# Hybrid transformer block with modulated norms, two feed-forwards, attention and convolution

A Trainium2 kernel in Tile, and a series of changes to it. Each change is traced through the code, then its result is given.

The kernel runs a feed-forward, a mixer of attention and gated convolution, and a second feed-forward over 512 tokens, each behind a norm whose scale and shift come from a conditioning vector. The large matrix products split both operands into a high and a low F32R part, and `mm3` accumulates three of the part products in PSUM. In each feed-forward the first two of the 22 column tiles are direct products. The other 20 use seven half-size products over 2 x 2 blocks, whose operands are the normalized chunks in `pairs`, their differences in `tsums` and the weights and weight sums built in `prep`. Large operands share the `NBLOCK` slots of tag `block`, many other tiles rotate through section pools, and Tile derives the semaphores between the DMA queues and the engines.

## The inputs

The reference program's inputs, by name, type and shape:

~~~text
x: float32 [1, 512, 1024]
c: float32 [1, 1024]
positions: int32 [1, 512]
w_ada: float32 [1, 1024, 9216]
b_ada: float32 [1, 9216]
norm_w: float32 [1, 3, 1024]
ffn_w13: float32 [1, 2, 1024, 5632]
ffn_w2: float32 [1, 2, 2816, 1024]
w_in: float32 [1, 1024, 4000]
q_a_norm: float32 [1, 256]
w_uq: float32 [1, 256, 768]
kv_a_norm: float32 [1, 128]
w_ukv: float32 [1, 128, 1024]
q_norm_nope: float32 [1, 64]
k_norm_nope: float32 [1, 64]
q_norm_rope: float32 [1, 32]
k_norm_rope: float32 [1, 32]
conv_w: float32 [1, 3, 512]
w_branch: float32 [1, 2, 512, 1024]
w_out: float32 [1, 1024, 1024]
~~~

## The kernel

This version passes the check below. Parts that the changes do not touch are left out, as marked.

~~~python
from contextlib import ExitStack
import concourse.bass as bass
import concourse.tile as tile
from concourse import mybir
from concourse._compat import with_exitstack
from concourse.masks import make_identity
F32 = mybir.dt.float32
F32R = mybir.dt.float32r
BF16 = mybir.dt.bfloat16
I32 = mybir.dt.int32
AF = mybir.ActivationFunctionType
ALU = mybir.AluOpType
AX = mybir.AxisListType
P = 128
T = 512
D = 1024
KD = D // P
NB = T // P
FF = 2816
NF = FF // P
H = 8
DN = 64
DR = 32
DH = DN + DR
DV = 64
RQ = 256
RKV = 128
CW = 512
CPROJ = RQ + RKV + DR
EPS = 1e-6
SCALE = float(DH) ** -0.5
WMAX = 1024
NBLOCK = 17
BUFS = {"ffn": {"slot": 5, "wide": 10, "sum": 4}, "mixer": {"slot": 11, "slot2": 4, "wr": 4, "wh": 4, "wl": 4}}
WSUB = 512
FIRST = (2, 2)
HALF = T // 2
PHASES = (((0, 6), (6, 14), (14, 22)), ((0, 8), (8, 16), (16, 22)))
PRODUCTS = (("Z3", "T3", 1, 0), ("G1", "B11", 0, 0), ("U2", "T4", 1, 1), ("Z1", "t1", 0, 1),
            ("Z2", "T2", 1, 0), ("G2", "B21", 0, 0), ("Z4", "B22", 0, 1))
OPERANDS = {"B11": (0, 0), "B12": (0, 1), "B21": (0, 2), "B22": (0, 3), "t1": (1, 0), "T3": (1, 1), "T2": (1, 2), "T4": (1, 3)}
PACK0 = (0, 8, 80, 104)
PACK1 = (0, RQ + RKV, 396, 428, 460, 476, 477, 478)
FILL = (4, (1, 1, 1, 0), (2, 1, 1, 1), (3, 2, 3, 3))
@with_exitstack
def tile_hybrid_block(ctx, tc, xT, pack0, pack1, pos, ada01, ada, w13f0, w13f1, w13a, w13b, w2, w_c, w_cg, w_uq, w_ukv,
                      w_br, w_out, out):
    nc = tc.nc
    const = ctx.enter_context(tc.tile_pool(name="const", bufs=1))
    act = ctx.enter_context(tc.tile_pool(name="act", bufs=1))
    tmp = ctx.enter_context(tc.tile_pool(name="tmp", bufs=2))
    psum = ctx.enter_context(tc.tile_pool(name="psum", bufs=1, space=bass.MemoryType.PSUM))
    dram = ctx.enter_context(tc.tile_pool(name="dram", bufs=1, space=bass.MemoryType.DRAM))
    def mm(name):
        return psum.tile([P, T], F32, tag="mm", name=name, bufs=3)
    def aux(name):
        return psum.tile([P, T], F32, tag="aux", name=name, bufs=5)
    def block(name, dt=F32):
        return act.tile([P, 4 * T], dt, tag="block", name=name, bufs=NBLOCK)
    section = {}
    def enter(kind):
        if section:
            section["ctx"].close()
        section["ctx"] = ctx.enter_context(ExitStack())
        section["kind"] = kind
        section["pool"] = section["ctx"].enter_context(tc.tile_pool(name=kind + str(section.setdefault("n", 0)), bufs=1, reuse_waits="tile"))
        section["n"] += 1
    def short(tag, n, name, dt=F32):
        return section["pool"].tile([P, n], dt, tag=tag, name=name, bufs=BUFS[section["kind"]][tag])
    def slot(name, dt=F32):
        return short("slot", T, name, dt)
    def slot2(name, dt=F32):
        return short("slot2", T, name, dt)
    def wide(name, dt=F32):
        return short("wide", WMAX, name, dt)
    enter("ffn")
    def halved(t):
        return t[:, :T], t[:, T:]
    def cols(pair, c0, n):
        return tuple(t[:, c0 : c0 + n] for t in pair)
    def split_to(hi, lo, src):
        nc.scalar.copy(out=hi, in_=src)
        nc.vector.tensor_tensor(out=lo, in0=src, in1=hi.bitcast(F32), op=ALU.subtract)
    def raw_load(src, n, name):
        raw = wide(f"wr_{name}") if section["kind"] == "ffn" else short("wr", WMAX, f"wr_{name}")
        nc.sync.dma_start(out=raw[:, :n], in_=src)
        return raw
    def weights(src, n, name):
        raw = raw_load(src, n, name)
        parts = []
        for c0 in range(0, n, WSUB):
            m = min(WSUB, n - c0)
            hi = short("wh", WSUB, f"wh_{name}_{c0}", F32R)
            lo = short("wl", WSUB, f"wl_{name}_{c0}", F32R)
            split_to(hi[:, :m], lo[:, :m], raw[:, c0 : c0 + m])
            parts.append((hi, lo))
        return lambda i: cols(parts[i * P // WSUB], i * P % WSUB, P)
    def mm3(ps, a, b, first, last, parts=False):
        nc.tensor.matmul(ps, a[0], b[0], start=first, stop=False, skip_group_check=parts)
        nc.tensor.matmul(ps, a[0], b[1], start=False, stop=False, skip_group_check=parts)
        nc.tensor.matmul(ps, a[1], b[0], start=False, stop=last, skip_group_check=parts)
    pk0 = const.tile([P, PACK0[-1]], F32, name="pk0")
    nc.sync.dma_start(out=pk0, in_=pack0)
    c_sb, bada_sb, nw_sb = (pk0[:, i:j] for i, j in zip(PACK0, PACK0[1:]))
    x_in = [block(f"x_in{g}") for g in range(2)]
    x = [x_in[k // 4][:, (k % 4) * T : (k % 4 + 1) * T] for k in range(KD)]
    w01 = [block(f"ada01_{j}") for j in range(2)]
    for k in range(KD):
        nc.sync.dma_start(out=x[k], in_=xT[k])
    nc.sync.dma_start(out=w01[0], in_=ada01[0])
    nc.sync.dma_start(out=w01[1], in_=ada01[1])
    pk1 = const.tile([P, PACK1[-1]], F32, name="pk1")
    pos_i = const.tile([P, NB], I32, name="pos_i")
    cnw, cw_sb, wqr_sb, wkr_sb, invf, wq96, wk96 = (pk1[:, i:j] for i, j in zip(PACK1, PACK1[1:]))
    ones_c = const.tile([P, 2], F32, name="ones_c")
    nc.vector.memset(ones_c, 1.0)
    ones_m = const.tile([P, P], F32, name="ones_m")
    nc.vector.memset(ones_m, 1.0)
    mhalf = const.tile([P, 24], F32, name="mhalf")
    nc.vector.memset(mhalf, -0.5)
    ident = const.tile([P, P], F32, name="ident")
    make_identity(nc, ident)
    identb = const.tile([P, P], BF16, name="identb")
    make_identity(nc, identb)
    negm = const.tile([P, P], BF16, name="negm")
# ... lines 126 to 128 left out
    c_act = const.tile([P, KD], F32, name="c_act")
    nc.scalar.activation(out=c_act, in_=c_sb, func=AF.Silu)
    mod = const.tile([P, 72], F32, name="mod")
    def mod_col(v, j, n=1):
        return mod[:, 8 * v + j : 8 * v + j + n]
    def ada_finish(v, j, n, ps):
        s, which = divmod(v, 3)
        b = bada_sb[:, 8 * v + j : 8 * v + j + n]
        m = mod_col(v, j, n)
        nc.vector.tensor_tensor(out=m, in0=ps, in1=b, op=ALU.add)
        if which == 1:
            nc.vector.scalar_tensor_tensor(out=m, in0=m, scalar=1.0, in1=nw_sb[:, 8 * s + j : 8 * s + j + n],
                                           op0=ALU.add, op1=ALU.mult)
        elif which == 2:
            nc.vector.tensor_scalar(out=m, in0=m, scalar1=0.5, scalar2=None, op0=ALU.mult)
    def scale_add(acc, src, k, first):
        c = c_act[:, k : k + 1]
        if first:
            nc.vector.tensor_scalar(out=acc, in0=src, scalar1=c, scalar2=None, op0=ALU.mult)
        else:
            nc.vector.scalar_tensor_tensor(out=acc, in0=src, scalar=c, in1=acc, op0=ALU.mult, op1=ALU.add)
    def ada_first(j):
# ... lines 151 to 164 left out
        for i, t in enumerate(pr):
            ks = slice(KD - np_ + 4 * i, min(KD, KD - np_ + 4 * i + 4))
            n = ks.stop - ks.start
            if j and i == 0:
                for a in range(n):
                    nc.scalar.activation(out=t[:, a], in_=w[:, ks.start + a, 0, :], func=AF.Copy,
                                         scale=c_act[:, ks.start + a : ks.start + a + 1])
            else:
                nc.gpsimd.tensor_tensor(out=t[:, :n], in0=w[:, ks, 0, :], op=ALU.mult,
                                        in1=c_act[:, ks].unsqueeze(2).to_broadcast([P, n, P]))
        if j:
            nc.gpsimd.tensor_tensor(out=pr[0], in0=pr[0], in1=pr[1], op=ALU.add)
        for n in (2, 1)[: 2 if j else 1]:
            nc.gpsimd.tensor_tensor(out=pr[0][:, :n], in0=pr[0][:, :n], in1=pr[0][:, n : 2 * n], op=ALU.add)
        sums = [[(pr[0][:, i, :], ones_c[:, 0:1]) for i in range(n)], []]
        for i, (v, ks) in enumerate(chains):
            if ks:
                sums[v].append((acc[:, i * P : (i + 1) * P], ones_c[:, 0:1]))
        left = [range(n0, KD - np_), range(nd, KD)]
        for v in (1, 0):
            ops = [(w[:, k, v, :], c_act[:, k : k + 1]) for k in left[v]] + sums[v]
            for i, (lhs, col) in enumerate(ops):
                nc.tensor.matmul(ps[:, v : v + 1], lhs, col, start=i == 0, stop=i == len(ops) - 1)
        for v in (1, 0):
            ada_finish(v, j, 1, ps[:, v : v + 1])
    ada_acc = {}
    def ada_unit(v, k):
        raw = raw_load(ada[v - 2, k // 2][:, k % 2], D, f"ada_{v}_{k}")
        if k == 0:
            if section["kind"] == "ffn":
                both = wide(f"ada_acc{v}")
                ada_acc[v] = [both[:, i * T : (i + 1) * T] for i in range(2)]
            else:
                ada_acc[v] = [slot(f"ada_acc{v}_{i}") for i in range(2)]
        for i in range(2):
            scale_add(ada_acc[v][i], raw[:, i * T : (i + 1) * T], k, k == 0)
        if k < KD - 1:
            return
        cs = tmp.tile([P, KD], F32, tag="ada_c", name=f"ada_c{v}")
        for i in range(2):
            pt = aux(f"ps_ada{v}_{i}")
            for j in range(4):
                nc.tensor.transpose(pt[:, j * P : (j + 1) * P], ada_acc[v][i][:, j * P : (j + 1) * P], ident)
            nc.vector.tensor_reduce(out=cs[:, 4 * i : 4 * i + 4], in_=pt.rearrange("p (j t) -> p j t", t=P), op=ALU.add, axis=AX.X)
        ada_finish(v, 0, KD, cs)
    ada_todo = [(v, k) for v in range(2, 9) for k in range(KD)]
    def ada_step(n):
        for _ in range(min(n, len(ada_todo))):
            ada_unit(*ada_todo.pop(0))
    def chunks(tiles):
        return [tiles[k // 4][:, (k % 4) * T : (k % 4 + 1) * T] for k in range(KD)]
    class Norm:
        def __init__(self, sub, tiles):
            self.sub, self.acc, self.steps = sub, None, iter(())
            self.tiles = tiles
            self.h, self.pairs, self.tsums = [], [], []
        @property
        def x(self):
            return chunks(self.tiles)
        def add(self, k, c0=0, n=T):
            sq = slot(f"sq{self.sub}_{k}_{c0}")
            nc.scalar.activation(out=sq[:, c0 : c0 + n], in_=self.x[k][:, c0 : c0 + n], func=AF.Square)
            if k == 0:
                self.acc = act.tile([P, T], F32, tag="nacc", name=f"nacc{self.sub}", bufs=1)
                nc.vector.tensor_copy(out=self.acc, in_=sq)
            else:
                a = self.acc[:, c0 : c0 + n]
                nc.vector.tensor_tensor(out=a, in0=a, in1=sq[:, c0 : c0 + n], op=ALU.add)
        def rstd(self, b0, nb):
            s = f"{self.sub}_{b0}"
            ps = aux(f"ps_ss{s}")
            for b in range(nb):
                nc.tensor.matmul(ps[:, b : b + 1], self.acc[:, (b0 + b) * P : (b0 + b + 1) * P], ones_c[:, 0:1],
                                 start=True, stop=True)
            v = tmp.tile([P, NB], F32, tag="nv", name=f"nv{s}")
            nc.vector.tensor_scalar(out=v[:, :nb], in0=ps[:, :nb], scalar1=1.0 / D, scalar2=EPS, op0=ALU.mult, op1=ALU.add)
            self.r = tmp.tile([P, NB], F32, tag="nr", name=f"nr{s}")
            nc.gpsimd.tensor_tensor(out=self.r[:, :nb], in0=v[:, :nb], in1=mhalf[:, :nb], op=ALU.pow)
        def spread(self, b0, nb):
            s = f"{self.sub}_{b0}"
            dg = slot(f"dg{s}")
            d3 = dg[:, : nb * P].rearrange("p (b t) -> p b t", t=P)
            nc.vector.tensor_tensor(out=d3, in0=ident.unsqueeze(1).to_broadcast([P, nb, P]),
                                    in1=self.r[:, :nb].unsqueeze(2).to_broadcast([P, nb, P]), op=ALU.mult)
            rb = aux(f"rb{s}")
            nc.tensor.matmul(rb[:, : nb * P], ones_m, dg[:, : nb * P], start=True, stop=True)
            return rb
        def chunk(self, k, rb, c0=0, n=T):
            if len(self.h) == k:
                if k % 2 == 0:
                    self.pairs.append(block(f"h{self.sub}_{k}", F32R))
                b, o = self.pairs[-1], k % 2 * T
                self.h.append((b[:, o : o + T], b[:, 2 * T + o : 3 * T + o]))
            hi, lo = cols(self.h[k], c0, n)
            g, sh = mod_col(3 * self.sub + 1, k), mod_col(3 * self.sub, k)
            x = self.x[k][:, c0 : c0 + n]
            if self.sub == 1:
                t = slot(f"ht{self.sub}_{k}_{c0}")[:, :n]
                nc.vector.scalar_tensor_tensor(out=t, in0=x, scalar=g, in1=rb[:, :n], op0=ALU.mult, op1=ALU.mult)
                nc.scalar.activation(out=hi, in_=t, func=AF.Identity, bias=sh)
                nc.vector.scalar_tensor_tensor(out=lo, in0=t, scalar=sh, in1=hi.bitcast(F32), op0=ALU.add, op1=ALU.subtract)
                return
            nc.vector.scalar_tensor_tensor(out=x, in0=x, scalar=g, in1=rb[:, :n], op0=ALU.mult, op1=ALU.mult)
            nc.scalar.activation(out=hi, in_=x, func=AF.Identity, bias=sh)
            nc.scalar.activation(out=x, in_=x, func=AF.Identity, bias=sh)
            nc.vector.tensor_tensor(out=lo, in0=x, in1=hi.bitcast(F32), op=ALU.subtract)
        def sums(self, i):
            h = self.raw(i)
            q = h.rearrange("p (q n) -> p q n", n=HALF)
            t = wide(f"T{self.sub}_{i}")
            t4 = t.rearrange("p (q n) -> p q n", n=HALF)
            nc.vector.tensor_tensor(out=t4[:, 0:2], in0=q[:, 0:2], in1=q[:, 1:4:2], op=ALU.subtract)
            nc.vector.tensor_tensor(out=t4[:, 2], in0=t4[:, 0], in1=q[:, 3], op=ALU.add)
            nc.vector.tensor_tensor(out=t4[:, 3], in0=q[:, 2], in1=t4[:, 2], op=ALU.subtract)
            b = block(f"T{self.sub}_{i}", F32R)
            split_to(b[:, :WMAX], b[:, WMAX:], t)
            self.tsums.append(b)
        def raw(self, i):
            return self.tiles[i // 2][:, i % 2 * WMAX : (i % 2 + 1) * WMAX]
        def operand(self, name, i):
            which, q = OPERANDS[name]
            b = (self.pairs, self.tsums)[which][i]
            return tuple(b[:, z * WMAX + q * HALF : z * WMAX + (q + 1) * HALF] for z in range(2))
        def prepare(self, b0, nb):
            self.rstd(b0, nb)
            yield
            rb = self.spread(b0, nb)
            for k in range(KD):
                self.chunk(k, rb, b0 * P, nb * P)
                yield
    class Residual:
        def __init__(self, i, prev, v_gate, dst):
            self.i, self.prev, self.v, self.dst = i, prev, v_gate, dst
            self.xin, self.part, self.tiles = {}, {}, [None, None]
        def room(self):
            self.tiles[:] = [block(f"x{self.i}_{g}") for g in range(2)]
            self.x = chunks(self.tiles)
        def fetch(self, m):
            if section["kind"] == "ffn":
                self.xin[m], self.part[m] = halved(wide(f"xin{self.i}_{m}"))
            else:
                self.xin[m] = slot2(f"xin{self.i}_{m}")
            nc.sync.dma_start(out=self.xin[m], in_=self.prev[m])
        def put(self, m, ps, c0=0, n=T):
            o = self.x[m][:, c0 : c0 + n]
            nc.vector.scalar_tensor_tensor(out=o, in0=ps, scalar=mod_col(self.v, m), in1=self.xin[m][:, c0 : c0 + n],
                                           op0=ALU.mult, op1=ALU.add)
            nc.sync.dma_start(out=self.dst[m][:, c0 : c0 + n], in_=o)
    def stream(units):
        w = [units[0][0]()]
        yield
        for i, (_, emit) in enumerate(units):
            if i + 1 < len(units):
                w.append(units[i + 1][0]())
            yield from emit(w[i])
    def whole(name, src, n, rhs, done):
        def emit(w):
            ps = mm(f"p_{name}")
            for k in range(n):
                mm3(ps, w(k), rhs[k], k == 0, k == n - 1)
                if k % 4 == 3:
                    if k == n - 1:
                        done(ps)
                        ada_step(1)
                    yield
        return (lambda: weights(src, n * P, name), emit)
    def out_rows(name, src, groups, rhs, res, norm, pace, keep=False):
        n_last = len(pace) // len(groups)
        jobs = [(m, 0, T) for m in range(KD - n_last)]
        jobs += [(m, c0, c0 + T // 2) for c0 in (0, T // 2) for m in range(KD - n_last, KD)]
        pace = iter(pace)
        kept = {}
        def unit(m, c0, c1, u):
            c, n = groups[u]
            def emit(w):
# ... lines 340 to 355 left out
            def load():
                if c0 == u == 0:
                    res.fetch(m)
                w = src(m)[:, c * P : (c + n) * P]
                if not keep or m < KD - n_last:
                    return weights(w, n * P, f"{name}{m}_{c0}_{u}")
                if c0 == 0:
                    b = block(f"{name}{m}", F32R)
                    kept[m] = b[:, : n * P], b[:, n * P : 2 * n * P]
                    split_to(*kept[m], raw_load(w, n * P, f"{name}{m}"))
                return lambda i: cols(kept[m], i * P, P)
            return (load, emit)
        return [unit(*j, u) for j in jobs for u in range(len(groups))]
    def drain(steps):
        for _ in steps:
            pass
    def run(jobs):
        w = {}
        drain(jobs[0][0](w))
        for i, (_, body) in enumerate(jobs):
            after = {}
            steps = jobs[i + 1][0](after) if i + 1 < len(jobs) else iter(())
            for _ in body(w):
                next(steps, None)
            drain(steps)
            w = after
    def split_wide(w, src, names, name):
        n = src.shape[1]
        if n <= T:
            hl = wide(f"{name}_hl", F32R)
            hi, lo = hl[:, :n], hl[:, T : T + n]
        else:
            hi, lo = wide(f"{name}_h", F32R)[:, :n], wide(f"{name}_l", F32R)[:, :n]
        split_to(hi, lo, src)
        m = n // len(names)
        for i, q in enumerate(names):
            w[q] = cols((hi, lo), i * m, m)
    def ffn(i, norm, spans, chunk, res, next_norm, pace):
        a_pieces = {}
        ab = []
        yd = [dram.tile([KD, P, T], F32, name=f"yd{i}_{z}") for z in range(2)]
        def evac(f, gate, up):
            if f % 2 == 0:
                ab.append(block(f"a{i}_{f}", F32R))
            o = (f % 2) * 2 * T
            hl = ab[-1][:, o : o + T], ab[-1][:, o + T : o + 2 * T]
            av = slot(f"av{i}_{f}")
            nc.scalar.activation(out=av, in_=gate, func=AF.Silu)
            nc.vector.tensor_tensor(out=av, in0=av, in1=up, op=ALU.mult)
            split_to(*hl, av)
            a_pieces[f] = hl
        first = FIRST[i]
        nt = 2 * first
        wf = []
        wb = []
        def first_weights(k):
            n = T * 4 // (nt * P)
            if k % n == 0:
                wb.append((block(f"wfh{i}_{k}", F32R), block(f"wfl{i}_{k}", F32R)))
            wf.append(cols(wb[-1], (k % n) * nt * P, nt * P))
            raw = raw_load((w13f0, w13f1)[i][k], nt * P, f"wf{i}_{k}")[:, : nt * P]
            split_to(*wf[k], raw)
        def pair_job(f):
            src = (w13a, w13b)[i][f - first]
            name = f"{i}_{f}"
            def prep(w):
                sa, sb = block(f"sa{name}"), block(f"sb{name}")
                nc.sync.dma_start(out=sa[:, T : 3 * T], in_=src[:, : 2 * T])
                nc.sync.dma_start(out=sb[:, T : 3 * T], in_=src[:, 2 * T :])
                a, b = (s.rearrange("p (q n) -> p q n", n=T) for s in (sa, sb))
                nc.vector.tensor_tensor(out=a[:, 0:4:3], in0=a[:, 1:3], in1=b[:, 2:3].to_broadcast([P, 2, T]), op=ALU.add)
                split_wide(w, sa[:, : 2 * T], ("Z3", "G1"), f"w0_{name}")
                yield
                nc.vector.tensor_tensor(out=b[:, 0], in0=a[:, 3], in1=a[:, 1], op=ALU.add)
                split_wide(w, sa[:, 2 * T :], ("U2", "Z1"), f"w1_{name}")
                yield
                nc.vector.tensor_tensor(out=b[:, 3], in0=b[:, 0], in1=b[:, 1], op=ALU.add)
                split_wide(w, sb[:, : 2 * T], ("Z2", "G2"), f"w2_{name}")
                yield
                split_wide(w, sb[:, 3 * T :], ("Z4",), f"w3_{name}")
            def body(w):
                banks = mm(f"g{name}"), aux(f"u{name}")
                gate, up = banks
                halves = [[t[:, :HALF], t[:, HALF:]] for t in banks]
                def product(j):
                    wn, bn, bank, half = PRODUCTS[j]
                    for c in range(KD // 2):
                        mm3(halves[bank][half], cols(w[wn], c * P, P), norm.operand(bn, c), j < 2 and c == 0, c == KD // 2 - 1, True)
                product(0)
                s = short("sum", 3 * HALF, f"s{name}")
                nc.scalar.copy(out=s[:, T:], in_=halves[1][0])
                product(1)
                yield
                product(2)
# ... lines 450 to 452 left out
                product(4)
                u = short("sum", 3 * HALF, f"u{name}")
                y = slot(f"y{name}")[:, :HALF]
                nc.vector.tensor_tensor(out=y, in0=halves[1][0], in1=s[:, :HALF], op=ALU.subtract)
                nc.vector.tensor_tensor(out=u[:, HALF:].rearrange("p (q n) -> p q n", n=HALF),
                                        in0=y.unsqueeze(1).to_broadcast([P, 2, HALF]),
                                        in1=s[:, HALF:].rearrange("p (q n) -> p q n", n=HALF), op=ALU.subtract)
                nc.vector.tensor_tensor(out=u[:, :HALF], in0=halves[1][1], in1=y, op=ALU.add)
                product(5)
                yield
                product(6)
                nc.vector.tensor_tensor(out=halves[0][1], in0=halves[0][1], in1=u[:, T:], op=ALU.subtract)
                evac(f, gate, u[:, :T])
                yield
            return prep, body
        def down_job(phase, m, c0, c1, n_last):
            f0, f1 = PHASES[i][phase]
            n = f1 - f0
            final = phase == len(PHASES[i]) - 1
            name = f"d{i}_{phase}_{m}_{c0}"
            def prep(w):
                if c0 == 0 and m == 0 and final:
                    res.room()
                if c0 == 0 and final:
                    res.fetch(m)
                    part[m] = res.part[m]
                elif c0 == 0 and phase:
                    part[m] = slot(f"y{name}")
                if c0 == 0 and phase:
                    nc.sync.dma_start(out=part[m], in_=yd[(phase - 1) % 2][m])
                if c0 == 0 and final:
                    nc.vector.scalar_tensor_tensor(out=res.xin[m], in0=part[m], scalar=mod_col(res.v, m), in1=res.xin[m],
                                                   op0=ALU.mult, op1=ALU.add)
                src = w2[i, m][:, f0 * P : f1 * P]
                if m < KD - n_last:
                    split_wide(w, raw_load(src, n * P, name)[:, : n * P], ("w",), name)
                elif c0 == 0:
                    b = block(name, F32R)
                    kept[m] = b[:, : n * P], b[:, WMAX : WMAX + n * P]
                    split_to(*kept[m], raw_load(src, n * P, name)[:, : n * P])
                yield
            def body(w):
                ps = mm(name)
                wt = w.get("w") or kept[m]
                if c0 and next_norm is not None:
                    for _ in range(next(pace_of)):
                        next(next_norm.steps, None)
                for k in range(n):
                    for h0 in range(c0, c1, HALF):
                        mm3(ps[:, h0 : h0 + HALF], cols(wt, k * P, P), cols(a_pieces[f0 + k], h0, HALF),
                            k == 0 and h0 == c0, k == n - 1 and h0 == c1 - HALF)
                    if k == n // 2:
                        yield
                if not final:
                    y = part[m] if phase else slot(f"y{name}")
                    if phase:
                        nc.vector.tensor_tensor(out=y, in0=ps, in1=y, op=ALU.add)
                    else:
                        nc.scalar.copy(out=y, in_=ps)
                    nc.sync.dma_start(out=yd[phase % 2][m], in_=y)
                    if i == 0:
                        ada_step(2 if m % 2 == phase % 2 else 1)
                else:
                    res.put(m, ps[:, c0:c1], c0, c1 - c0)
                    if next_norm is not None:
                        next_norm.add(m, c0, c1 - c0)
                        if m == KD - 1:
                            drain(next_norm.steps)
                            next_norm.steps = next_norm.prepare(c0 // P, (c1 - c0) // P)
                yield
            return prep, body
        part, kept = {}, {}
        pace_of = iter(pace)
        jobs = []
        for p, (f0, f1) in enumerate(PHASES[i]):
            jobs += [pair_job(f) for f in range(max(f0, first), f1)]
            n_last = len(pace) if p == len(PHASES[i]) - 1 else 0
            jobs += [down_job(p, m, 0, T, n_last) for m in range(KD - n_last)]
            jobs += [down_job(p, m, c0, c0 + HALF, n_last) for c0 in (0, HALF) for m in range(KD - n_last, KD)]
        ps = [(aux if t < 2 else mm)(f"pf{i}_{t}") for t in range(nt)]
        for c0, c1 in spans:
            for k in range(KD):
                if len(wf) < KD:
                    first_weights(k)
                chunk(c0, k)
                for t in range(nt):
                    for h0 in range(c0, c1, HALF):
                        mm3(ps[t][:, h0 : h0 + HALF], cols(wf[k], t * P, P), cols(norm.h[k], h0, HALF),
                            k == 0 and h0 == c0, k == KD - 1 and h0 == c1 - HALF)
        for k in range(KD // 2):
            norm.sums(k)
        for f in range(first):
            evac(f, ps[2 * f], ps[2 * f + 1])
        if i == 0:
            nc.sync.dma_start(out=pk1, in_=pack1)
            nc.sync.dma_start(out=pos_i, in_=pos)
            rope_tables()
        run(jobs)
    rope_tab = {}
    def rope_tables():
        nc.vector.tensor_scalar(out=wq96, in0=wq96, scalar1=SCALE, scalar2=None, op0=ALU.mult)
        rope_tmp = block("rope_tmp")
        def rope_tile(i):
            return rope_tmp[:, 64 * i : 64 * i + 64].rearrange("p (b f) -> p b f", f=16)
# ... lines 557 to 561 left out
        TWO_PI = 6.283185307179586
        C1, C2 = 6.28125, 0.0019340515136718750
        C3 = TWO_PI - C1 - C2
        MAGIC = 12582912.0
# ... lines 566 to 581 left out
        for nm, w in (("q", wqr_sb), ("k", wkr_sb)):
            for fn in ("cos", "sin"):
                tb = const.tile([P, NB, DR], F32, name=f"rt_{nm}{fn}")
# ... lines 585 to 594 left out
    def first_chunk(c0, k):
        if k + 1 < KD:
            ada_first(k + 1)
        n0.chunk(k, rb0)
    x1d = dram.tile([KD, P, T], F32, name="x1d")
    x2d = dram.tile([KD, P, T], F32, name="x2d")
# ... lines 601 to 612 left out
    kr_raw = act.tile([P, NB, DR], F32, name="kr_raw")
    cst = act.tile([P, NB, 4], F32, name="cst")
    crs = act.tile([P, NB, 4], F32, name="crs")
    cT_hl = []
    def room():
        for t in wuq:
            yield t[:, 2 * 768 : 2 * 768 + 3 * P]
        t = block("cT", F32R)
        for i in range(5):
            yield cols((t,), i * 3 * P, 3 * P)[0]
        yield slot("cTl3", F32R)[:, : 3 * P]
# ... lines 624 to 644 left out
    def latent_transposed(b):
        cn = lat[b]
        pt = aux(f"pcT{b}")
        for j in range(3):
            nc.tensor.transpose(pt[:, j * P : (j + 1) * P], cn[:, j * P : (j + 1) * P], ident)
        hl = tuple(next(cT_room) for z in "hl")
        split_to(*hl, pt[:, : 3 * P])
        cT_hl.append(hl)
    wukv_b = block("wukv", F32R)
    wukv = wukv_b[:, :1024], wukv_b[:, 1024:]
    def qkv_weights():
        for k in range(2):
            raw = raw_load(w_uq[k], 768, f"wuq{k}")
            split_to(*cols(wuq, k * 768, 768), raw[:, :768])
        split_to(*wukv, raw_load(w_ukv, 1024, "wukv"))
    vb = block("vh", F32R), block("vl", F32R)
    kT = [tuple(block(f"kT{z}{g}", F32R) for z in "hl") for g in range(2)]
    oad = dram.tile([4, P, T], F32, name="oad")
    qT = {}
    qkv_ps = {}
    def qkv_products(b):
# ... lines 666 to 674 left out
        rs = tmp.tile([P, 24], F32, tag="qrs", name=f"qrs{b}")
        st = tmp.tile([P, 24], F32, tag="qst", name=f"qst{b}")
# ... lines 677 to 684 left out
    def qkv_transposed(b):
        pqn, pqr, pkn, rs = qkv_ps[b]
        q_s, k_s = ([slot(f"{nm}s{b}_{g}")[:, : 4 * DH].rearrange("p (h d) -> p h d", d=DH) for g in range(2)] for nm in "qk")
        def bc(i, h0, nh, d):
            return rs[:, i * 8 + h0 : i * 8 + h0 + nh].unsqueeze(2).to_broadcast([P, nh, d])
        for g in range(2):
# ... lines 691 to 721 left out
    class Bank:
        def __init__(self, b, g, h0, nh):
            self.b, self.g, self.h0, self.nh, self.n, self.s = b, g, h0, nh, (b + 1) * P, f"{b}_{g}_{h0}"
        def softmax(self):
# ... lines 726 to 735 left out
            nmax = tmp.tile([P, 4], F32, tag="nmax", name=f"nmax{s}", bufs=4)
# ... lines 737 to 740 left out
            sm = tmp.tile([P, 4], F32, tag="sm", name=f"sm{s}", bufs=4)
# ... lines 742 to 744 left out
            ri = tmp.tile([P, 4], F32, tag="ri", name=f"ri{s}", bufs=4)
# ... lines 746 to 750 left out
        def transpose(self):
            pt = aux(f"pt{self.s}")
            m = self.nh * self.n
            for j in range(m // P):
                nc.tensor.transpose(pt[:, j * P : (j + 1) * P], self.p_sb[:, j * P : (j + 1) * P], ident)
            self.pT = tuple(slot(f"pT{z}{self.s}", F32R) for z in "hl")
            split_to(*cols(self.pT, 0, m), pt[:, :m])
# ... lines 758 to 773 left out
    def gate(g, m, rhs, done):
        y = []
        def tanh(pg):
            y.append(slot2(f"gs{g}_{m}"))
            nc.scalar.activation(out=y[0], in_=pg, func=AF.Tanh, scale=0.5)
        def times(py):
            nc.vector.scalar_tensor_tensor(out=y[0], in0=y[0], scalar=1.0, in1=py, op0=ALU.add, op1=ALU.mult)
            done(m, y[0])
        return [whole(f"gate{g}_{m}", w_cg[12 + 8 * g + m], KD, n1.h, tanh),
                whole(f"br{g}_{m}", w_br[m][:, 4 * g * P : 4 * (g + 1) * P], 4, rhs, times)]
# ... lines 784 to 787 left out
        def copy(ps):
            t.append(slot2(f"xv_sb{j}"))
            nc.scalar.copy(out=t[0], in_=ps)
        def taps(ps):
            u = slot2(f"u{j}")
            nc.vector.tensor_tensor(out=u, in0=t[0], in1=ps, op=ALU.mult)
            t.append(slot2(f"ct{j}"))
            nc.vector.tensor_scalar(out=t[1], in0=u, scalar1=cw_sb[:, 3 * j + 2 : 3 * j + 3], scalar2=None, op0=ALU.mult)
            for tap in (1, 2):
                nc.vector.scalar_tensor_tensor(out=t[1][:, tap:], in0=u[:, : T - tap],
                                               scalar=cw_sb[:, 3 * j + 2 - tap : 3 * j + 3 - tap],
                                               in1=t[1][:, tap:], op0=ALU.mult, op1=ALU.add)
        def times(ps):
            nc.vector.tensor_tensor(out=t[1], in0=t[1], in1=ps, op=ALU.mult)
            split_to(*oc[j], t[1])
        return [(f"{nm}{j}", w_cg[u + j], f) for nm, u, f in (("xv", 0, copy), ("gc", 8, taps), ("gb", 4, times))]
    ycd = dram.tile([KD, P, T], F32, name="ycd")
    def keep(m, y):
        nc.sync.dma_start(out=ycd[m], in_=y)
    def in_halves(x_part, g_part):
        (name_x, src_x, done_x), (name_g, src_g, done_g) = x_part, g_part
        w, ps = [None, None], [None, None]
        def part(i, c0, c1):
            for k in range(KD):
                mm3(ps[i][:, c0:c1], w[i](k), cols(n1.h[k], c0, c1 - c0), k == 0, k == KD - 1)
                if k % 4 == 3:
                    if c0 and k == KD - 1:
                        (done_x, done_g)[i](ps[i])
                    if c0 or k == KD - 1:
                        yield
        def emit_x(wx):
            w[0], ps[0] = wx, mm(f"p_{name_x}")
            yield from part(0, 0, T // 2)
        def emit_g(wg):
            w[1], ps[1] = wg, mm(f"p_{name_g}")
            yield from part(1, 0, T // 2)
            yield from part(0, T // 2, T)
            yield from part(1, T // 2, T)
# ... lines 826 to 829 left out
    def fill(n):
        for _ in range(n):
            next(under, None)
# ... lines 833 to 876 left out
    def merge(m, y):
        yc = slot2(f"yc{m}")
        nc.sync.dma_start(out=yc, in_=ycd[m])
        nc.vector.tensor_tensor(out=y, in0=y, in1=yc, op=ALU.add)
        if m % 2 == 0:
            mb.append(block(f"mg{m}", F32R))
        z = (m % 2) * 2 * T
        mg[m] = mb[-1][:, z : z + T], mb[-1][:, z + T : z + 2 * T]
        split_to(*mg[m], y)
# ... lines 886 to 889 left out
    units = [u for m in range(KD) for u in gate(0, m, oas, merge)]
    units += out_rows("wo", lambda m: w_out[m], [(0, KD)], mg, r2, n2, (1, 1, 3), True)
    drain(stream(units))
    enter("ffn")
    def second_chunk(c0, k):
        for _ in range((0, 0, 1, 2, 2, 2, 2, 2)[k] if c0 == 0 else 0):
            next(n2.steps, None)
    r3 = Residual(3, x2d, 8, out)
    ffn(1, n2, ((0, HALF), (HALF, T)), second_chunk, r3, None, (0,))
_OUT = (KD, P, T)
def _layouts(i):
    import numpy as np
    def a(name):
        return np.asarray(i[name])
    def cols(v, n):
        return v.reshape(n, P).T
    def kmajor(w, n):
        k = w.shape[0] // P
        return w.reshape(k, P, n, P).transpose(2, 1, 0, 3).reshape(n, P, k * P)
    w_in = a("w_in")[0]
    c0 = CPROJ
    conv_in, gates = w_in[:, c0 : c0 + 3 * CW], w_in[:, c0 + 3 * CW :]
    uq = a("w_uq")[0].reshape(2, P, H, DH)
    ukv = a("w_ukv")[0].reshape(P, H, DN + DV)
    w13 = a("ffn_w13")[0].reshape(2, KD, P, 2, NF, P)
    def pairs(j, f0, f1):
        return w13[j][..., f0:f1, :].transpose(0, 1, 3, 2, 4).reshape(KD, P, 2 * (f1 - f0) * P)
    def tiles(j, f0):
        w = w13[j][..., f0:, :].reshape(4, 2, P, 2, NF - f0, P).transpose(4, 2, 3, 1, 0, 5)
        return np.stack([w[:, :, g, z] for g, z in ((0, 0), (1, 1), (0, 1), (1, 0))], axis=2).reshape(NF - f0, P, 2 * D)
    def rows(v):
        return np.broadcast_to(v, (P, v.size))
    def head(v):
        return np.concatenate([v, np.ones(P - DN, v.dtype)])[:, None]
    inv_freq = np.float32(1.0) / (np.float32(10000.0) ** (np.arange(0, DR, 2, dtype=np.float32) / np.float32(DR)))
    w_ada = a("w_ada")[0].reshape(KD, P, 9, D)
    d = {
        "xT": a("x")[0].T.reshape(KD, P, T),
        "pack0": np.concatenate([cols(a("c")[0], KD), cols(a("b_ada")[0], 72), cols(a("norm_w")[0].reshape(-1), 24)], axis=1),
        "pack1": np.concatenate([rows(a("q_a_norm")[0]), rows(a("kv_a_norm")[0]),
                                 a("conv_w")[0].T.reshape(4, P, 3).transpose(1, 0, 2).reshape(P, 12),
                                 rows(a("q_norm_rope")[0]), rows(a("k_norm_rope")[0]), rows(inv_freq),
                                 head(a("q_norm_nope")[0]), head(a("k_norm_nope")[0])], axis=1),
        "pos": cols(a("positions")[0], NB),
        "ada01": w_ada[:, :, :2].reshape(KD, P, 2, KD, P).transpose(3, 1, 0, 2, 4).reshape(KD, P, 2 * D),
        "ada": w_ada[:, :, 2:].reshape(4, 2, P, 7, D).transpose(3, 0, 2, 1, 4),
        "w13f0": pairs(0, 0, FIRST[0]),
        "w13f1": pairs(1, 0, FIRST[1]),
        "w13a": tiles(0, FIRST[0]),
        "w13b": tiles(1, FIRST[1]),
        "w2": np.stack([kmajor(a("ffn_w2")[0, j], KD) for j in range(2)]),
        "w_c": w_in[:, :c0].reshape(4, 2, P, c0).transpose(0, 2, 1, 3).reshape(4, P, 2 * c0),
        "w_cg": np.concatenate([kmajor(conv_in, 12), kmajor(gates, 16)]),
        "w_uq": np.concatenate([uq[..., :DN].reshape(2, P, H * DN), uq[..., DN:].reshape(2, P, H * DR)], axis=-1),
        "w_ukv": np.concatenate([ukv[..., :DN].reshape(P, H * DN), ukv[..., DN:].reshape(P, H * DV)], axis=-1),
        "w_br": a("w_branch")[0].reshape(2, 4, P, KD, P).transpose(3, 2, 0, 1, 4).reshape(KD, P, D),
        "w_out": kmajor(a("w_out")[0], KD),
    }
    return {k: np.ascontiguousarray(v) for k, v in d.items()}
def kernel(**inputs):
# ... lines 950 to 956 left out
    for name, a in _layouts(inputs).items():
        arrays[f"in_{name}_dram"] = a
        args.append(nc.dram_tensor(f"in_{name}_dram", a.shape, _mybir.dt.from_np(a.dtype), kind="ExternalInput").ap())
    args.append(nc.dram_tensor("out_0_dram", _OUT, _mybir.dt.float32, kind="ExternalOutput").ap())
# ... lines 961 to 966 left out
~~~

## The check

Each version is built for the chip and then run in the instruction-level simulator with its race detector on. The run must end, and the outputs must be finite and agree with the reference within bounds. A version can fail by a data race (a PSUM bank conflict among them), a semaphore race, a deadlock, NaN or inf, wrong values, a read of memory that it has not written, or a refusal by the build. The simulator fills memory that was never written with NaN and refuses most reads of bytes that still belong to an earlier tile. Tile gives a tile its slot at its first write; tiles of one tag take their slots in the order in which the code first writes them, while other ready work may be reordered; a deadlock over slots is found when the kernel is built.

## Change 1, to the kernel above

~~~diff
--- before.py
+++ after.py
@@ -251,9 +251,9 @@
             return rb
         def chunk(self, k, rb, c0=0, n=T):
             if len(self.h) == k:
-                if k % 2 == 0:
+                if k < KD // 2:
                     self.pairs.append(block(f"h{self.sub}_{k}", F32R))
-                b, o = self.pairs[-1], k % 2 * T
+                b, o = self.pairs[k % 4], k // 4 * T
                 self.h.append((b[:, o : o + T], b[:, 2 * T + o : 3 * T + o]))
             hi, lo = cols(self.h[k], c0, n)
             g, sh = mod_col(3 * self.sub + 1, k), mod_col(3 * self.sub, k)
~~~

In `chunk`, each `pairs` block now holds normalized chunks k and k + 4 instead of two neighbours, and all four blocks are requested during the first four chunks. Two things are to be checked: whether `pairs[i]` holds the same two chunks that `sums` combines through `raw(i)` and that the `tiles` weights assume, and whether the earlier first writes of the `h` blocks fit the `NBLOCK` slots.

`b, o = self.pairs[k % 4], k // 4 * T` puts chunks c and c + 4 into `pairs[c]`, so `pairs[1]` holds chunks 1 and 5. `raw(1)` returns columns 1024 to 2047 of `self.tiles[0]`, which `chunks` names chunks 2 and 3, and `tsums[1]` is built from those. `tiles` keeps `.reshape(4, 2, P, 2, NF - f0, P)`, so column group 1 of each weight quarter also belongs to chunk 2 or 3.

`product` multiplies weight group c by `norm.operand(bn, c)`. The first half of the gate sums `("G1", "B11", 0, 0)` and `("G2", "B21", 0, 0)`: weight chunks 0, 2, 4, 6 meet activations 0, 1, 2, 3, and 1, 3, 5, 7 meet 4, 5, 6, 7. Only two of the eight terms match. Column tiles 0 and 1 read `norm.h[k]` and stay right; the other 20 of 22 are wrong.

For the slots, each norm still asks for four `h` blocks. In the first norm the printed requests up to chunk 3 are two `x_in`, two `ada01`, two `wf` and four `h` blocks, 10 of 17. The build goes through, every operand is written, and the output carries mismatched products.

Verdict: it gives wrong values.

Result: the version gave wrong values.

~~~text
output 0 (1, 512, 1024): relative error 1.077e+00 (under 2e-2 is asked for); farthest at (0, 344, 817): -15.575565338134766 for 20.3813533782959
~~~

## Change 2, to the kernel above

~~~diff
--- before.py
+++ after.py
@@ -251,9 +251,9 @@
             return rb
         def chunk(self, k, rb, c0=0, n=T):
             if len(self.h) == k:
-                if k % 2 == 0:
+                if k < KD // 2:
                     self.pairs.append(block(f"h{self.sub}_{k}", F32R))
-                b, o = self.pairs[-1], k % 2 * T
+                b, o = self.pairs[k % 4], k // 4 * T
                 self.h.append((b[:, o : o + T], b[:, 2 * T + o : 3 * T + o]))
             hi, lo = cols(self.h[k], c0, n)
             g, sh = mod_col(3 * self.sub + 1, k), mod_col(3 * self.sub, k)
@@ -269,18 +269,15 @@
             nc.scalar.activation(out=x, in_=x, func=AF.Identity, bias=sh)
             nc.vector.tensor_tensor(out=lo, in0=x, in1=hi.bitcast(F32), op=ALU.subtract)
         def sums(self, i):
-            h = self.raw(i)
-            q = h.rearrange("p (q n) -> p q n", n=HALF)
+            (b11, b12), (b21, b22) = ((x[:, :HALF], x[:, HALF:]) for x in (self.x[i], self.x[i + 4]))
             t = wide(f"T{self.sub}_{i}")
-            t4 = t.rearrange("p (q n) -> p q n", n=HALF)
-            nc.vector.tensor_tensor(out=t4[:, 0:2], in0=q[:, 0:2], in1=q[:, 1:4:2], op=ALU.subtract)
-            nc.vector.tensor_tensor(out=t4[:, 2], in0=t4[:, 0], in1=q[:, 3], op=ALU.add)
-            nc.vector.tensor_tensor(out=t4[:, 3], in0=q[:, 2], in1=t4[:, 2], op=ALU.subtract)
+            t1, t3, t2, t4 = (t[:, q * HALF : (q + 1) * HALF] for q in range(4))
+            for o, p, q, op in ((t1, b11, b12, ALU.subtract), (t3, b12, b22, ALU.subtract), (t2, t1, b22, ALU.add),
+                                (t4, b21, t2, ALU.subtract)):
+                nc.vector.tensor_tensor(out=o, in0=p, in1=q, op=op)
             b = block(f"T{self.sub}_{i}", F32R)
             split_to(b[:, :WMAX], b[:, WMAX:], t)
             self.tsums.append(b)
-        def raw(self, i):
-            return self.tiles[i // 2][:, i % 2 * WMAX : (i % 2 + 1) * WMAX]
         def operand(self, name, i):
             which, q = OPERANDS[name]
             b = (self.pairs, self.tsums)[which][i]
@@ -420,8 +417,8 @@
             name = f"{i}_{f}"
             def prep(w):
                 sa, sb = block(f"sa{name}"), block(f"sb{name}")
-                nc.sync.dma_start(out=sa[:, T : 3 * T], in_=src[:, : 2 * T])
-                nc.sync.dma_start(out=sb[:, T : 3 * T], in_=src[:, 2 * T :])
+                for s, q, part in ((sa, 1, src[0][:, :T]), (sa, 2, src[1][:, T:]), (sb, 2, src[1][:, :T]), (sb, 1, src[0][:, T:])):
+                    nc.sync.dma_start(out=s[:, q * T : (q + 1) * T], in_=part)
                 a, b = (s.rearrange("p (q n) -> p q n", n=T) for s in (sa, sb))
                 nc.vector.tensor_tensor(out=a[:, 0:4:3], in0=a[:, 1:3], in1=b[:, 2:3].to_broadcast([P, 2, T]), op=ALU.add)
                 split_wide(w, sa[:, : 2 * T], ("Z3", "G1"), f"w0_{name}")
@@ -915,8 +912,7 @@
     def pairs(j, f0, f1):
         return w13[j][..., f0:f1, :].transpose(0, 1, 3, 2, 4).reshape(KD, P, 2 * (f1 - f0) * P)
     def tiles(j, f0):
-        w = w13[j][..., f0:, :].reshape(4, 2, P, 2, NF - f0, P).transpose(4, 2, 3, 1, 0, 5)
-        return np.stack([w[:, :, g, z] for g, z in ((0, 0), (1, 1), (0, 1), (1, 0))], axis=2).reshape(NF - f0, P, 2 * D)
+        return w13[j][..., f0:, :].transpose(3, 2, 1, 0, 4).reshape(NF - f0, 2, P, D)
     def rows(v):
         return np.broadcast_to(v, (P, v.size))
     def head(v):
~~~

The change pairs chunks k and k + 4 in `chunk` and `sums`, drops `raw`, stores the `tiles` weights in plain chunk order, and loads `sa` and `sb` with four DMAs. Two things are to be checked: whether `pairs`, `tsums` and the weight quarters in `sa` and `sb` all follow one chunk pairing, and whether the `block` slots suffice when four `h` blocks are first written early.

`self.pairs[k % 4], k // 4 * T` puts chunks c and c + 4 into `pairs[c]`, whose quarters are B11, B12, B21 and B22. `sums(c)` reads `self.x[c]` and `self.x[c + 4]` and writes t1, T3, T2, T4 to quarters 0 to 3, the indices in `OPERANDS`. `tiles` now gives gate and up rows with chunk k at column 128k. The four DMAs put gate chunks 0–3 and up chunks 4–7 into quarters 1 and 2 of `sa`, gate chunks 4–7 and up chunks 0–3 into those of `sb`. Group c therefore means chunks c and c + 4 everywhere.

A norm still owns four `h` blocks; the first norm's second and fourth are now first written at k = 1 and k = 3. After its loop two `x_in`, four `wf`, four `h` and four `T` blocks make 14 of 17. When the `h` blocks of `n2` are requested, the printed lines hold four `mg`, three kept `wo` and two residual blocks, which with four `h` blocks make 13. When those of the mixer's norm are requested, the last phase holds two residual blocks, four `a` blocks and one kept block per entry of its pace, which is not printed; with four `h` blocks, seven slots are left for the kept blocks. The remaining slots belong to blocks of earlier jobs, whose readers do not take the new `h` blocks, so no wait closes on itself.

Verdict: it passes the check.

Result: the version passed the check.

## Change 3, to the kernel above

~~~diff
--- before.py
+++ after.py
@@ -269,13 +269,12 @@
             nc.scalar.activation(out=x, in_=x, func=AF.Identity, bias=sh)
             nc.vector.tensor_tensor(out=lo, in0=x, in1=hi.bitcast(F32), op=ALU.subtract)
         def sums(self, i):
-            h = self.raw(i)
-            q = h.rearrange("p (q n) -> p q n", n=HALF)
+            (b11, b12), (b21, b22) = ((x[:, :HALF], x[:, HALF:]) for x in (self.x[i], self.x[i + 4]))
             t = wide(f"T{self.sub}_{i}")
-            t4 = t.rearrange("p (q n) -> p q n", n=HALF)
-            nc.vector.tensor_tensor(out=t4[:, 0:2], in0=q[:, 0:2], in1=q[:, 1:4:2], op=ALU.subtract)
-            nc.vector.tensor_tensor(out=t4[:, 2], in0=t4[:, 0], in1=q[:, 3], op=ALU.add)
-            nc.vector.tensor_tensor(out=t4[:, 3], in0=q[:, 2], in1=t4[:, 2], op=ALU.subtract)
+            t1, t3, t2, t4 = (t[:, q * HALF : (q + 1) * HALF] for q in range(4))
+            for o, p, q, op in ((t1, b11, b12, ALU.subtract), (t3, b12, b22, ALU.subtract), (t2, t1, b22, ALU.add),
+                                (t4, b21, t2, ALU.subtract)):
+                nc.vector.tensor_tensor(out=o, in0=p, in1=q, op=op)
             b = block(f"T{self.sub}_{i}", F32R)
             split_to(b[:, :WMAX], b[:, WMAX:], t)
             self.tsums.append(b)
~~~

The change rewrites `sums` to form t1, T3, T2 and T4 by four separate subtractions and additions over `self.x[i]` and `self.x[i + 4]`, instead of over `raw(i)`. Two things are to be checked: whether the four results land in the quarters that `OPERANDS` names, and whether the chunks combined in `tsums[i]` are those held by `pairs[i]` and matched by the weights from `tiles`.

`t1, t3, t2, t4` are columns q * HALF to (q + 1) * HALF of `t` for q = 0 to 3. They receive b11 − b12, b12 − b22, t1 + b22 and b21 − t2. `OPERANDS` gives t1, T3, T2 and T4 the indices 0, 1, 2 and 3 of `tsums`, so each result lies in the quarter its name selects.

`chunk` fills `self.pairs[-1]` with chunks 2c and 2c + 1, so `pairs[1]` holds 2 and 3. `tiles` reshapes the chunk axis to `4, 2`, so weight group 1 belongs to chunks 2 and 3 too. `sums(1)` now reads `self.x[1]` and `self.x[5]`, and no i makes the pair i, i + 4 equal to 2i, 2i + 1.

The first half of the gate uses only G1·B11 and G2·B21 and stays right. `("Z3", "T3", 1, 0)`, `("U2", "T4", 1, 1)`, `("Z1", "t1", 0, 1)` and `("Z2", "T2", 1, 0)` multiply weights of one pair by differences of another, so their terms no longer cancel. The second half of the gate and both halves of up are wrong in 20 of 22 column tiles, and `evac` passes them on.

Verdict: it gives wrong values.

Result: the version gave wrong values.

~~~text
output 0 (1, 512, 1024): relative error 1.113e+00 (under 2e-2 is asked for); farthest at (0, 360, 520): 14.397418022155762 for -24.8502197265625
~~~
